# A change to a kernel

A Trainium2 kernel in raw Bass. Each change is traced through the code before it is run; then its result is given, and at the end why.

## The inputs

From the reference program:

~~~python
D_MODEL = 1024
BATCH = 1
SEQ = 256
DEPTH = 1
HEAD_DIM = 64
ATTN_HEADS = 8
ATTN_WIDTH = ATTN_HEADS * HEAD_DIM
ROPE_DIM = HEAD_DIM // 4
ROPE_THETA = 500000.0
DILATED_PATTERNS = ((128, 1), (512, 4), (2048, 16))
HG_HEADS = 4
HG_EXPAND = 128
HG_VDIM = 128
HG_KDIM = HG_HEADS * HG_EXPAND
HG_WIDTH = HG_HEADS * HG_VDIM
HG_CHUNK = 64
MIX_WIDTH = ATTN_WIDTH + HG_WIDTH
IN_SIZES = (ATTN_WIDTH, ATTN_WIDTH, ATTN_WIDTH, HG_KDIM, HG_KDIM, HG_WIDTH, HG_WIDTH)
IN_COLS = sum(IN_SIZES)
D_FF = 2816
EPS = 1e-6
NEG_INF = -1e30
DEPTH_2 = 2
CHUNK = 64
D_A = D_MODEL // 2
S5_H = 16
S5_G = D_A // S5_H
S5_P = 64
DT_MIN = 1e-3
DT_MAX = 1e-1
D_B = D_MODEL - D_A
POOL_WINDOWS = (2, 4, 8, 16)
POOL_GROUPS = len(POOL_WINDOWS)
POOL_C = D_B // POOL_GROUPS
SB_HEADS = 16
SB_HEAD_DIM = D_MODEL // SB_HEADS
SB_BLOCK = 128
N_EXPERTS = 16
N_EXPERT_GROUPS = 4
EXPERTS_PER_GROUP = N_EXPERTS // N_EXPERT_GROUPS
TOP_K = 2
D_EXPERT = 512
PLE_DIM = 256
LN_EPS = 1e-5
F32 = jnp.float32
def setup_inputs(seed=0):
    out = dict(first_inputs(seed))
    for name, value in second_inputs(seed + 1).items():
        if name != "x":
            out[name + "_2"] = value
    return out
def setup_inputs(seed=0):
    import zlib
    import numpy as np
    out = dict(_drawn_inputs(seed))
    spreads = {}
    factors = {'q_norm': 3.985,
     'k_norm': 4.227,
     's5_lambda_re_2': 64.0,
     's5_b_re_2': 3.438,
     'ffn2_norm': 3.438,
     's5_b_im_2': 6.584,
     's5_c_re_2': 2.778,
     's5_c_im_2': 3.234,
     'ln_ffn_g_2': 2.814,
     'ln_ffn_b_2': 2.954}
    for name, (base, spread) in spreads.items():
        noise = np.random.default_rng([zlib.crc32(name.encode()), seed]).standard_normal(out[name].shape)
        drawn = base * np.exp(spread * noise) if base else spread * noise
        out[name] = jnp.asarray(drawn.astype(out[name].dtype))
    for name, factor in factors.items():
        out[name] = (out[name] * factor).astype(out[name].dtype)
    return out
~~~

## The kernel

This version passes the check below. Parts that the changes do not touch are left out, as marked.

~~~python
from contextlib import ExitStack, nullcontext
import math
import numpy as np
import concourse.bass as bass
from concourse import mybir
from concourse.alu_op_type import AluOpType as ALU
F32 = mybir.dt.float32
I32 = mybir.dt.int32
F32R = mybir.dt.float32r
ACT = mybir.ActivationFunctionType
AX = mybir.AxisListType.X
T = 256
# ... lines 13 to 27 left out
    at, out = 0, {}
# ... lines 29 to 35 left out
class Signal:
# ... lines 37 to 44 left out
    def mark(self, *key, by=1):
        self.line.n += by
        self.value[key] = self.line.n
        return self.line.sem, by
    def at(self, *key):
        return self.line.sem, self.value.get(key, 1)
    def now(self):
        return self.line.sem, self.line.n
class Counting:
    def __getattr__(self, name):
        return self
    def __call__(self, *args, **kw):
        return self
    def __lt__(self, other):
        return self
    def __enter__(self):
        return self
    def __exit__(self, *args):
        return False
def build(nc, a):
    ctx = ExitStack()
    with ctx:
        base = -(-nc.sbuf_base // 512) * 512
        mem = [0]
        def place(name, at, cols, dt=F32):
            return nc.alloc_sbuf_tensor_at(name, [128, cols], dt, offset=base + 4 * at)[:, :]
        def sb(name, cols, dt=F32):
            at = mem[0]
            mem[0] += -(-cols // 16) * 16
            return place(name, at, cols, dt)
        ring = sb("ring", (RING + SPLIT) * SCOLS)
        halves = place("halves", mem[0] - (RING + SPLIT) * SCOLS, (RING + SPLIT) * SCOLS, F32R)
        xs_at = mem[0]
        Xs = sb("Xs", 2048)
# ... lines 79 to 85 stand in the diff
        PR = sb("PR", pn)
        CO = sb("CO", cn)
        SM = sb("SM", 704)
        flag = sb("flag", 16, I32)[:, 0:1]
        rwh, rwl = sb("rwh", 240, F32R), sb("rwl", 240, F32R)
        identr = sb("identr", 128, F32R)
        rest = -(-mem[0] // 128) * 128
        rest_cols = (nc.sbuf_usable_end - base) // 4 - rest
        FB = 9728
        HS, HF = place("HS", rest + FB, 1024), place("HF", rest + FB + 1024, 1024)
        HTh, HTl = place("HTh", rest + FB + 2048, 1024, F32R), place("HTl", rest + FB + 3072, 1024, F32R)
        TMP = place("TMP", rest + FB + 4096, 2048)
        n_phase = [0]
        def phase(start=0):
            n_phase[0] += 1
            at, tag = [start], f"p{n_phase[0]}_"
            def carve(cols, dt=F32):
                at[0] += cols
                assert at[0] <= rest_cols, (at, rest_cols)
                return place(f"{tag}{at[0]}", rest + at[0] - cols, cols, dt)
            carve.at = at
            return carve
        banks = [ctx.enter_context(nc.psum_tensor(f"pb{i}", [128, 512], F32)) for i in range(8)]
        def sem(name):
            return ctx.enter_context(nc.semaphore(name))
        lines = []
        def line(name):
            lines.append(Line(sem(name)))
            return lines[-1]
        def signal(name, on=None):
            return Signal(on or line(name))
# ... lines 117 to 125 left out
        XT3 = [x.rearrange("p (k t) -> p k t", k=8) for x in (XTh, XTl)]
# ... lines 127 to 132 left out
        def mm(e, out, l, r, start, stop, **kw):
            return e.matmul(out, l, r, start=start, stop=stop, **kw)
        def mm3(e, out, l, r, start, stop):
            mm(e, out, l[0], r[0], start, False)
            mm(e, out, l[0], r[1], False, False)
            return mm(e, out, l[1], r[0], False, stop)
        def both(x, f):
            return [f(y) for y in x]
# ... lines 141 to 170 left out
        for i in range(2):
# ... lines 172 to 181 left out
            first = len(plan)
            for p in range(9):
                for n in range(2):
                    if p < 8:
                        for half in range(2):
                            for x in (2 * p, 2 * p + 1):
                                plan_one((("moe", i), "w13", x, n, half), a["moe_w13"][i, x, n, half])
# ... lines 189 to 191 left out
            whole.update(range(first, len(plan)))
# ... lines 193 to 212 left out
        high, low, used = signal("w_high"), signal("w_low"), signal("w_used")
        extra = [place(f"extra{i}", at, SCOLS) for i, at in enumerate((xt_at, xt_at + 2048, rest + 11520, rest + 13568, rest + 15744, rest + 17792))]
# ... lines 215 to 225 left out
        def act_split(e, c, upto):
            for n in range(c.split, min(upto + 1, len(plan))):
                if n not in whole:
                    e.wait_ge(land[home[n]], landed[n])
                    if high_gone[n] >= 0:
                        e.wait_ge(*used.at(high_gone[n]))
                    e.copy(split_of(n)[0], raw_of(n)).then_inc(*high.mark(n))
                c.split = n + 1
        def dve_split(e, c, upto):
            for n in range(c.split, min(upto + 1, len(plan))):
                if n not in whole:
                    h, l = split_of(n)
                    e.wait_ge(*high.at(n))
                    e.tensor_tensor(l, raw_of(n), h.bitcast(F32), ALU.subtract).then_inc(*low.mark(n))
                c.split = n + 1
        def weights(e, key, **view):
            n = index[key]
            e.wait_ge(*low.at(n))
# ... lines 244 to 249 left out
        def sp_stream(e):
            for n, src in enumerate(plan):
                if gone[n] >= 0:
                    e.wait_ge(*used.at(gone[n]))
# ... lines 254 to 267 left out
        def dve_rms(e, c, key, add):
            for t in range(2):
# ... lines 270 to 276 left out
                e.wait_ge(*c.chain.now())
# ... lines 278 to 281 left out
                e.wait_ge(*c.chain.now())
# ... lines 283 to 285 left out
        def act_root(e, key, between=None):
# ... lines 287 to 292 left out
        def pe_turn(e, key, src3, ready, between=None, into=(4, 5, 6, 7)):
            for t in range(2):
                if t and between:
                    between()
                for kp in range(4):
                    if kp % 2 == 0:
                        e.wait_ge(*ready(t, kp // 2))
# ... lines 300 to 304 left out
        def act_xt(e, key, weight, into=(4, 5, 6, 7)):
            for kp in range(4):
                P = banks[into[kp]]
                e.wait_ge(*turned.at(key, kp))
                if weight is None:
                    e.copy(XTh[:, kp * 512:kp * 512 + 512], P[:, :]).then_inc(*xt_high.mark(key, kp, 0))
                else:
                    for k in range(2):
                        i = 2 * kp + k
                        e.activation(XT3[0][:, i, :], P[:, k * 256:k * 256 + 256], ACT.Copy,
                                     scale=weight[:, i:i + 1]).then_inc(*xt_high.mark(key, kp, k))
        def dve_xt(e, key, weight, into=(4, 5, 6, 7)):
            for kp in range(4):
                P = banks[into[kp]]
                if weight is None:
                    f = slice(kp * 512, kp * 512 + 512)
                    e.wait_ge(*xt_high.at(key, kp, 0))
                    e.tensor_tensor(XTl[:, f], P[:, :], XTh[:, f].bitcast(F32), ALU.subtract).then_inc(*xt_low.mark(key, kp))
                else:
                    e.wait_ge(*xt_high.at(key, kp, 1))
                    for k in range(2):
                        i = 2 * kp + k
                        r = e.scalar_tensor_tensor(XT3[1][:, i, :], P[:, k * 256:k * 256 + 256], weight[:, i:i + 1],
                                                   XT3[0][:, i, :].bitcast(F32), ALU.mult, ALU.subtract)
                    r.then_inc(*xt_low.mark(key, kp))
        acc_half, acc_part = signal("acc_half"), signal("acc_part")
        def dve_add(e, key, t, h, ready, scale_x, scale_acc, first=0):
            e.wait_ge(*ready)
            x, P = X3[:, t, h * 512:h * 512 + 512], banks[first + 2 * t + h][:, :]
            if scale_x is None:
                i = e.scalar_tensor_tensor(x, P, scale_acc, x, ALU.mult, ALU.add)
            else:
                i = e.scalar_tensor_tensor(x, x, scale_x, P, ALU.mult, ALU.add)
            i.then_inc(*x_new.mark(key, t, h))
            e.wait_ge(*x_new.now())
        def acc_done(name, last, t, h):
            return used.at(last) if t and h else acc_part.at(name, t, h)
# ... lines 342 to 360 stand in the diff
                self.key, self.groups, self.lag, self.slots = key, groups, lag, 2 * lag + 2
# ... lines 362 to 385 stand in the diff
                for c in range(2):
                    n = 2 * g + c
                    for t in range(2):
                        for h in range(2):
                            i = mm3(e, banks[2 * t + h][:, :], both(f.hT, lambda x: x[:, n % f.slots, t * 128:t * 128 + 128]),
                                    both(W, lambda x: x[:, c, h * 512:h * 512 + 512]), n == 0, False)
                i.then_inc(*used.mark(blk))
            for g in range(f.groups):
                up(2 * g)
                up(2 * g + 1)
                if f.lag <= g < f.groups - 1:
                    down(g - f.lag)
            g = f.groups - 2
            pe_finish(e, f.key, [(f.key, "w2", g), (f.key, "w2", g + 1)], lambda n: both(f.hT, lambda x: x[:, n % f.slots, :]),
                      2 * f.groups, lambda j: f.h_low.at(f.key, 2 * (g + j) + 1))
        def act_ffn(e, c, f, aside):
            for g in range(f.groups):
                if g in aside:
# ... lines 404 to 413 stand in the diff
                    e.copy(f.hT[0][:, n % f.slots, :], HF[:, s:s + 256]).then_inc(*f.h_high.mark(f.key, n))
                    act_split(e, c, blk + SPLIT)
                if f.lag <= g < f.groups - 1:
                    act_split(e, c, index[f.key, "w2", g - f.lag] + SPLIT)
        def dve_ffn(e, c, f, aside):
            for g in range(f.groups):
                if g in aside:
                    aside[g]()
# ... lines 422 to 429 stand in the diff
                    dve_split(e, c, blk + SPLIT)
                if f.lag <= g < f.groups - 1:
                    dve_split(e, c, index[f.key, "w2", g - f.lag] + SPLIT)
        ffns = [FFN(f"ffn{i}", f"f{i}_", GROUPS, 1, (HTh, HTl)) for i in (1, 2)]
        def pe_down(e, name, lhs3, groups, first=0, kcount=8, by=1, turn=0, free=None, between=None):
            for g in groups:
                blk, W = weights(e, (name, g), c=2)
                for c, t in order(2 * g + 2 == kcount):
                    k = 2 * g + c
                    if c and t == 0 and between:
                        between()
                    for h in range(2):
                        if free and k == 0:
                            e.wait_ge(*free(2 * t + h))
                        i = mm3(e, banks[first + 2 * t + h][:, :],
                                both(lhs3, lambda x: x[:, (k + turn) % kcount, t * 128:t * 128 + 128]),
                                both(W, lambda x: x[:, c, h * 512:h * 512 + 512]), k == 0, k == kcount - 1)
                    if k == kcount - 1 and t == 0:
                        i.then_inc(*acc_half.mark(name))
                i.then_inc(*used.mark(blk, by=by))
        def pe_proj(e, key, rhs3, P, fresh=None):
            blk, W = weights(e, key, k=8)
            for c in range(2):
                for k in range(8):
                    if fresh and c == 0 and k % 2 == 0:
                        e.wait_ge(*xt_low.at(fresh, k // 2))
                    i = mm3(e, P[:, c * 256:c * 256 + 256], both(W, lambda x: x[:, k, c * 128:c * 128 + 128]),
                            both(rhs3, lambda x: x[:, k, :]), k == 0, k == 7)
            i.then_inc(*used.mark(blk))
        half_done = signal("half_done")
        def pe_tok(e, name, b0, b1, fresh=None, between=None):
            for half in range(2):
                blk, W = weights(e, (name, half), k=4)
                for t, b in ((0, b0), (1, b1)):
                    for k in range(4):
                        if fresh and t == 0 and k % 2 == 0:
                            e.wait_ge(*xt_low.at(fresh, 2 * half + k // 2))
                        i = mm3(e, banks[b][:, :], both(XT3, lambda x: x[:, 4 * half + k, t * 128:t * 128 + 128]),
                                both(W, lambda x: x[:, k, :]), half == 0 and k == 0, half == 1 and k == 3)
                    if half == 1 and t == 0:
                        i.then_inc(*half_done.mark(name))
                i.then_inc(*used.mark(blk))
                if half == 0 and between:
                    between()
        def tok_done(e, name, t):
            if t == 0:
                e.wait_ge(*half_done.at(name))
            else:
                e.wait_ge(*used.at(index[name, 1]))
# ... lines 479 to 483 left out
        def act_constants(e):
            e.wait_ge(l_par, 16)
            e.copy(rwh[:, 0:128], par("rw"))
            e.activation(rwh[:, 128:240], par("rw", 0, 112), ACT.Copy, scale=0.0).then_inc(*rw_high.mark())
            e.wait_ge(l_con, 16)
            e.copy(identr, ident).then_inc(*ident_done.mark())
# ... lines 490 to 492 left out
        def dve_constants(e, c):
# ... lines 494 to 497 left out
            e.wait_ge(*c.chain.now())
# ... lines 499 to 502 left out
            e.wait_ge(*c.chain.now())
            e.reciprocal(l1, l1).then_inc(*c.chain.mark())
            e.wait_ge(*c.chain.now())
            e.tensor_tensor(lbs, l0, l1, ALU.mult).then_inc(*c.chain.mark())
            e.wait_ge(*c.chain.now())
# ... lines 508 to 511 left out
        V, HI, SHG = carve(1024), carve(1024), carve(1024)
# ... lines 513 to 645 left out
        def pe_gate(e, first, stop):
            for n in range(first, stop):
                half, t, k, part = n // 24, n // 12 % 2, n // 3 % 4, n % 3
                blk, W = index[("w_tok", 4), half], both(split_of(index[("w_tok", 4), half]), lambda x: x.rearrange("p (k n) -> p k n", k=4))
                if n % 24 == 0:
                    e.wait_ge(*low.at(blk))
                if half == 0 and k == 0 and part == 0:
                    e.wait_ge(*qk_norm.at(1, t))
                i = mm(e, banks[6 + t][:, :], XT3[part == 2][:, 4 * half + k, t * 128:t * 128 + 128], W[part == 1][:, k, :],
                       half == 0 and k == 0 and part == 0, half == 1 and k == 3 and part == 2)
                if n % 24 == 23:
                    i.then_inc(*used.mark(blk))
                elif n == 35:
                    i.then_inc(*half_done.mark(("w_tok", 4)))
        def pe_mix(e):
            pe_proj(e, ("w_hf", 0), XT3, banks[0], "mix")
            pe_proj(e, ("w_hf", 1), XT3, banks[1])
            pe_proj(e, ("w_hq", 0), XT3, banks[2])
            pe_proj(e, ("w_hq", 1), XT3, banks[3])
# ... lines 665 to 675 left out
            for i in range(10):
# ... lines 677 to 680 left out
                elif i == 3:
# ... lines 682 to 689 left out
            pe_down(e, "w_out", XT3, range(1), 2, free=lambda b: att_max.at(6 + b) if b < 2 else pt_kept.at(4 + b))
# ... lines 691 to 694 left out
            pe_down(e, "w_out", XT3, range(1, 2), 2)
            e.wait_ge(*mix_low.at("rec", 1))
            pe_finish(e, "w_out", [("w_out", 2), ("w_out", 3)], lambda k: both(XT3, lambda x: x[:, k, :]), 8, first=2)
        def act_mix(e, c):
            act_split(e, c, index["w_hf", 0] + SPLIT - 1)
            for g in range(2):
                e.wait_ge(*used.at(index["w_hf", g]))
# ... lines 702 to 713 left out
            for i in range(2):
                for half in range(2):
                    act_split(e, c, index[("w_tok", i), half] + SPLIT - 1 + (half == 0))
# ... lines 717 to 738 left out
            def turned_p(h):
# ... lines 740 to 742 left out
                e.copy(PT[h % NP], banks[4 + h % 2][:, 0:384]).then_inc(*pt_kept.mark(h))
            def values(hp):
                e.wait_ge(*att_v.at(2 * hp + 1))
                e.copy(XT3[0][:, hp, :], banks[6 + hp % 2][:, 0:256]).then_inc(*mix_high.mark("pv", hp))
            def kept_head(h):
                e.wait_ge(*att_masked.at(h))
                e.copy(ksT[:, h * 256:h * 256 + 256], banks[h % 2][:, 256:512]).then_inc(*ks_kept.mark(h))
# ... lines 750 to 759 left out
            def rec_xt():
                for hp in range(2):
                    e.wait_ge(*rec_turned.at(hp))
                    e.activation(XTh[:, (4 + 2 * hp) * 256:(6 + 2 * hp) * 256], banks[1 - hp][:, :], ACT.Copy,
# ... lines 764 to 775 left out
            e.copy(prev[:, 0:512], banks[0][:, :]).then_inc(*state_0.mark())
            act_split(e, c, index[("w_tok", 2), 1] + SPLIT)
            for i in range(12):
# ... lines 779 to 782 left out
                elif i == 3:
                    kept(4, 6, SHG, ACT.Silu)
# ... lines 785 to 792 left out
                elif i == 10:
# ... lines 794 to 797 left out
        def dve_mix(e, c):
            for g in range(2):
                dve_split(e, c, index["w_hf", g] + SPLIT)
            e.wait_ge(*lb_done.now())
# ... lines 802 to 812 left out
            e.wait_ge(*scan_done.now())
# ... lines 814 to 818 left out
            for g in range(2):
                s = E1[:, g * 512:g * 512 + 512]
                e.wait_ge(*used.at(index["w_hq", g]))
                e.tensor_tensor(s, s, banks[2 + g][:, :], ALU.mult).then_inc(*q_dec.mark(g))
                dve_split(e, c, index["w_hq", g] + SPLIT)
            for i in range(2):
                for half in range(2):
                    dve_split(e, c, index[("w_tok", i), half] + SPLIT - 1 + (half == 0))
                for t in range(2):
                    e.wait_ge(*qk_sq.at(i, t))
                    e.tensor_reduce(hs3[i][:, t, :], q4[i][:, t, :, :], AX, ALU.add).then_inc(*c.chain.mark())
                    e.wait_ge(*c.chain.now())
# ... lines 831 to 834 left out
                    e.wait_ge(*c.chain.now())
# ... lines 836 to 847 left out
            def scaled(h):
# ... lines 849 to 851 left out
                e.wait_ge(*c.chain.now())
# ... lines 853 to 855 left out
            def values(hp):
                e.wait_ge(*mix_high.at("pv", hp))
                e.tensor_tensor(XT3[1][:, hp, :], banks[6 + hp % 2][:, 0:256], XT3[0][:, hp, :].bitcast(F32),
# ... lines 859 to 865 left out
            def states(n):
# ... lines 867 to 870 left out
                else:
                    e.wait_ge(*state_n.now())
# ... lines 873 to 879 left out
            def gated():
                e.wait_ge(*rec_root.at())
                e.reciprocal(rss, rss).then_inc(*c.chain.mark())
                e.wait_ge(*c.chain.now())
# ... lines 884 to 889 left out
            def rec_xt():
                for hp in range(2):
                    f = slice((4 + 2 * hp) * 256, (6 + 2 * hp) * 256)
                    e.wait_ge(*mix_high.at("rec", hp))
                    e.scalar_tensor_tensor(XTl[:, f], banks[1 - hp][:, :], par("hgn"), XTh[:, f].bitcast(F32), ALU.mult,
# ... lines 895 to 901 left out
            for i in range(12):
# ... lines 903 to 910 left out
                elif i == 1:
                    states(1)
                    dve_split(e, c, index[("w_tok", 4), 0] + SPLIT)
                elif i == 2:
                    states(2)
                elif i == 3:
                    dve_split(e, c, index[("w_tok", 4), 1] + SPLIT)
                elif i == 9:
                    means()
                elif i == 10:
                    gated()
# ... lines 922 to 924 left out
        def pool_mix(e, c):
# ... lines 926 to 928 left out
            for i in range(2):
                for t in range(2):
# ... lines 931 to 934 left out
                    e.wait_ge(*c.chain.now())
# ... lines 936 to 943 left out
                    e.wait_ge(*c.chain.now())
                    e.tensor_tensor(x1, R[0], R[1], ALU.subtract)
                    e.tensor_tensor(x2, R[2], R[3], ALU.add).then_inc(*roped.mark(i, t))
                    e.wait_ge(*roped.now())
        mag, r4, lam_re, lam_im = small(16), small(16), small(16), small(16)
        CS5 = place("turns", rest, 2048).rearrange("p (a c q m) -> p a c q m", a=4, c=2, q=4)
        CW = place("c_powers", rest + 2048, 4096).rearrange("p (l c j h) -> p l c j h", l=4, c=2, j=16)
        c_raw = place("c_raw", rest + 6144, 1024)
        BW = [[place(f"b_power{k}{x}", rest + 6144 + 1024 * k + 512 * x, 512) for x in range(2)] for k in range(3)]
        BW.append([par("bre"), par("bim")])
        BK = [[x.rearrange("p (q n) -> p q n", q=4) for x in y] for y in BW]
        b_lanes = place("b_lanes", rest + FB, 1024).rearrange("p (c j h) -> p c j h", c=2, j=16)
        KL = place("recent", rest + FB + 2048, 2048).rearrange("p (l q n) -> p l q n", l=4, q=4)
# ... lines 957 to 972 left out
        def dve_tables(e, c):
            lre, lim = par("lre"), par("lim")
            def then(i):
                i.then_inc(*c.chain.mark())
                e.wait_ge(*c.chain.now())
# ... lines 978 to 988 left out
            e.wait_ge(*s5_cos.now())
# ... lines 990 to 1015 left out
        def dve_lam(e, c, step):
            def then(i):
                i.then_inc(*c.chain.mark())
                e.wait_ge(*c.chain.now())
# ... lines 1020 to 1034 left out
        def pool_tables(e, c):
            A, B, C, E = (TMP[:, 512 * i:512 * i + 512] for i in range(4))
            def then(i):
                i.then_inc(*c.chain.mark())
                e.wait_ge(*c.chain.now())
# ... lines 1040 to 1096 left out
        yh, yl = place("y_high", rest + FB + 5120, 1024, F32R), place("y_low", rest + FB + 1024, 1024, F32R)
        ygs = [x.rearrange("p (k t) -> p k t", k=4) for x in (yh, yl)]
        yg = place("y", rest + 8192, 1024)
        sg = place("glu", xt_at + 2048, 1024)
# ... lines 1101 to 1105 left out
        ST = place("states", rest + 6144, 2048).rearrange("p (a c q m) -> p a c q m", a=4, c=2, q=4)
        RA, RB, RW = (place(f"rot{i}", rest + 8192 + 512 * i, 512) for i in range(3))
        b_at = pr_at + po["bre"][0]
        ZZ = [place(f"decayed{i}", b_at + 512 * i, 512) for i in range(2)]
        RP, RQ = (place(f"rot_out{i}", rest + FB + 512 * i, 512) for i in range(2))
        PM = place("windows", rest + FB + 1024, 1024).rearrange("p (g c t) -> p g c t", g=4, c=2)
# ... lines 1112 to 1173 left out
        def pe_pool_mix(e):
            blk, W = weights(e, "pool_w", k=4)
            e.wait_ge(*win_low.at(1))
            for gp in range(2):
                P = banks[gp]
                for k in range(2):
                    g = 2 * gp + k
                    i = mm3(e, P[:, k * 256:k * 256 + 256], both(W, lambda x: x[:, g, :]),
                            both(ygs, lambda x: x[:, g, :]), True, True)
                i.then_inc(*(pool_mixed.mark() if gp == 0 else used.mark(blk)))
        def pe_ssm(e):
            pe_proj(e, ("ab_u", 0), XT3, banks[0], "ssm")
            pe_proj(e, ("ab_u", 1), XT3, banks[1])
# ... lines 1187 to 1196 left out
            pe_down(e, "ab_out", XT3, range(2), turn=4)
            blk, W = weights(e, "w_glu", k=4)
            e.wait_ge(*y_low.at(3))
            for mp in range(2):
                P = banks[4 + 2 * mp]
                for c in range(2):
                    m = 2 * mp + c
                    for k in range(4):
                        i = mm3(e, P[:, c * 256:c * 256 + 256], both(W, lambda x: x[:, k, m * 128:m * 128 + 128]),
                                both(ygs, lambda x: x[:, k, :]), k == 0, k == 3)
                i.then_inc(*(glu_half.mark() if mp == 0 else used.mark(blk)))
            pe_finish(e, "ab_out", [("ab_out", 2), ("ab_out", 3)], lambda k: both(XT3, lambda x: x[:, k - 4, :]), 8,
                      lambda j: cat_low.at(j))
        def act_ssm(e, c):
            e.wait_ge(*tables_done.at())
            for n in range(2):
                e.wait_ge(*used.at(index["ab_u", n]))
                e.copy(uT[:, n * 512:n * 512 + 512], banks[n][:, :]).then_inc(*in_kept.mark(n))
# ... lines 1215 to 1217 left out
            for a_ in range(2):
                r = slice(32 * a_, 32 * a_ + 32)
                e.copy(KL[r, :, :, r], banks[2][r, :].rearrange("p (q l h) -> p l q h", q=4, l=4)).then_inc(*recent_act.mark(a_))
            act_split(e, c, index["ab_v", 0] + SPLIT)
            for t in range(2):
                tok_done(e, "ab_v", t)
                e.copy(VT3[:, t, :], banks[t][:, :]).then_inc(*v_kept.mark(t))
            act_split(e, c, index["ab_v", 1] + SPLIT)
            for gp in range(2):
                e.wait_ge(*windowed.at(gp))
                e.copy(yh[:, gp * 512:gp * 512 + 512], banks[2 + gp][:, :]).then_inc(*win_high.mark(gp))
            for g in range(4):
                if g % 2 == 0:
                    e.wait_ge(*(used.at(index["pool_w"]) if g else pool_mixed.at()))
# ... lines 1232 to 1234 left out
            for q in range(4):
                e.wait_ge(*y_done.at(q))
                e.activation(yg3[:, q, :], y_bank(q), ACT.Gelu_apprx_tanh).then_inc(*y_gelu.mark(q))
                e.wait_ge(*y_gelu.now())
                e.copy(ygs[0][:, q, :], yg3[:, q, :]).then_inc(*y_high.mark(q))
# ... lines 1240 to 1242 left out
            for mp in range(2):
                dst = sg[:, mp * 512:mp * 512 + 512]
                e.wait_ge(*(used.at(index["w_glu"]) if mp else glu_half.at()))
                e.activation(dst, banks[4 + 2 * mp][:, :], ACT.Sigmoid).then_inc(*glu_sig.mark(mp))
                e.wait_ge(*glu_done.at(mp))
                e.copy(XTh[:, mp * 512:mp * 512 + 512], dst).then_inc(*cat_high.mark(mp))
            act_split(e, c, index["w_glu"] + SPLIT)
        def dve_ssm(e, c):
            def then(i):
                i.then_inc(*c.chain.mark())
                e.wait_ge(*c.chain.now())
            def unit(a_):
# ... lines 1255 to 1262 left out
                e.wait_ge(*rotated.now())
# ... lines 1264 to 1267 left out
                e.wait_ge(*decayed.now())
# ... lines 1269 to 1281 left out
            e.wait_ge(*recent_dve.now())
# ... lines 1283 to 1294 left out
            e.wait_ge(*state_re.now())
            e.wait_ge(*state_im.at(3))
            e.tensor_copy(RW[:, 0:1], RW[:, 0:1]).then_inc(*rotated.mark("all"))
            for g in range(4):
                P = banks[g // 2]
                e.wait_ge(*pool_high.at(g | 1))
                e.scalar_tensor_tensor(XT3[1][:, 4 + g, :], P[:, g % 2 * 256:g % 2 * 256 + 256], par("ps", g, 1),
                                       XT3[0][:, 4 + g, :].bitcast(F32), ALU.mult, ALU.subtract).then_inc(*pool_low.mark(g))
# ... lines 1303 to 1307 left out
            for mp in range(2):
# ... lines 1309 to 1312 left out
                e.tensor_tensor(XTl[:, f], sg[:, f], XTh[:, f].bitcast(F32), ALU.subtract).then_inc(*cat_low.mark(mp))
            dve_split(e, c, index["w_glu"] + SPLIT)
        def pool_ssm(e, c):
            e.wait_ge(*used.at(ffns[1].last))
            e.memset(KL, 0.0).then_inc(*recent_zero.mark())
            for a_ in range(4):
# ... lines 1319 to 1323 left out
                e.wait_ge(*c.chain.now())
# ... lines 1325 to 1331 left out
        moe_half, moe_end = ([sem(f"moe_{x}{i}") for i in range(2)] for x in ("half", "end"))
# ... lines 1333 to 1342 left out
        def dve_norm(e, c, i, add):
            def then(s):
                s.then_inc(*c.chain.mark())
                e.wait_ge(*c.chain.now())
# ... lines 1347 to 1380 left out
            e.wait_ge(*x_new.now())
# ... lines 1382 to 1460 left out
        def act_stick(e, c):
# ... lines 1462 to 1465 left out
            def values(g):
                for hp in (2 * g, 2 * g + 1):
                    e.wait_ge(*sb_o.at(hp))
                    e.copy(OT3[0][:, hp, :], values_bank(hp)[:, 0:256]).then_inc(*o_high.mark(hp))
            for v in range(2):
                for half in range(2):
                    act_split(e, c, index[("sb_v", v), half] + SPLIT - 1 + (half == 0))
                for t in range(2):
                    tok_done(e, ("sb_v", v), t)
                    e.copy(SV3[:, t, v * 512:v * 512 + 512], banks[4 + 2 * v + t][:, :]).then_inc(*sv_kept.mark(v, t))
            act_split(e, c, index[("sb_v", 1), 1] + SPLIT)
            for g in range(4):
                e.wait_ge(*used.at(index["sb_q", g]))
# ... lines 1479 to 1501 left out
        def dve_stick(e, c):
# ... lines 1503 to 1513 left out
            for g in range(4):
                e.wait_ge(*used.at(index["sb_k", g]))
# ... lines 1516 to 1564 left out
        scores, gated, ple_kept = signal("scores"), signal("gated"), signal("ple_kept")
# ... lines 1566 to 1571 left out
        def pe_ple_proj(e, i):
            key = "stick" if i else "ssm"
            n, W = weights(e, ("p", i), k=2)
            blk, V = weights(e, (("ple_proj", i), 0), k=2)
# ... lines 1576 to 1584 left out
            j.then_inc(*used.mark(blk, by=2))
# ... lines 1586 to 1590 left out
        def act_ple_last(e, i):
            e.wait_ge(*used.at(index[("ple_proj", i), 0]))
            e.copy(ple[:, 1536:2048], banks[3][:, :]).then_inc(*ple_kept.mark(i))
# ... lines 1594 to 1607 left out
        def act_logits(e, i):
            e.wait_ge(*logits.at(i))
            e.copy(LGT[0:16, :], banks[0][0:16, 0:256]).then_inc(*logits_kept.mark(i))
# ... lines 1611 to 1613 left out
        def dve_router(e, c, i):
            def then(j):
                j.then_inc(*c.chain.mark())
                e.wait_ge(*c.chain.now())
# ... lines 1618 to 1646 left out
            e.tensor_tensor(g3, g3, wsum.unsqueeze(2).to_broadcast([128, 2, 16]), ALU.mult).then_inc(*gated.mark(i))
        def pe_places(e, i):
            P = banks[0]
            mask2 = mask.rearrange("p (t e) -> p t e", t=2)
            e.wait_ge(*gated.at(i))
# ... lines 1652 to 1657 left out
        def dve_places(e, c, i):
            def then(j):
                j.then_inc(*c.chain.mark())
                e.wait_ge(*c.chain.now())
# ... lines 1662 to 1700 left out
        def act_before_moe(e, c, i):
# ... lines 1702 to 1705 left out
            e.copy(XNr, Xs).then_inc(*x_copied.mark(i))
            for b in (0, 1, 3, 2):
                if b == 0:
                    e.wait_ge(*acc_half.at(("ple_gate", i)))
                elif b == 3:
                    e.wait_ge(*used.at(index[("ple_gate", i), 3]))
                e.activation(gate_sig[:, b * 512:b * 512 + 512], banks[4 + b][:, :], ACT.Sigmoid).then_inc(*ple_gate.mark(i, b))
            for q, b in enumerate((0, 1, 3, 2)):
                e.wait_ge(*first_gathered.at(i, q))
                e.copy(XG[0][:, q * 512:q * 512 + 512], banks[4 + b][:, :]).then_inc(*first_kept.mark(i, q))
        def dve_before_moe(e, c, i):
# ... lines 1717 to 1720 left out
            e.wait_ge(*gated.at(i))
            e.tensor_copy(gate_parts[:, :, 0:16], g3).then_inc(*c.chain.mark())
            e.wait_ge(*c.chain.now())
# ... lines 1724 to 1730 left out
            for b in (0, 1, 3, 2):
                dst = ple[:, b * 512:b * 512 + 512]
                x = X3[:, b // 2, (b % 2) * 512:(b % 2) * 512 + 512]
                e.wait_ge(*ple_gate.at(i, b))
                e.tensor_tensor(dst, dst, gate_sig[:, b * 512:b * 512 + 512], ALU.mult).then_inc(*ple_mul.mark(i, b))
                e.wait_ge(*ple_mul.now())
                e.scalar_tensor_tensor(x, x, ALPHA, dst, ALU.mult, ALU.add).then_inc(*ple_added.mark(i, b))
# ... lines 1738 to 1742 left out
            e.wait_ge(*c.chain.now())
# ... lines 1744 to 1768 left out
        def pe_slots(e, s):
            i = s.i
            def up(p, n, half):
                U = banks[5 + n]
                if half == 0 and p:
                    e.wait_ge(*s.mul.at(p - 1, n))
                    if n == 0 and p % 2 == 0:
                        e.wait_ge(*s.x_kept.at(p // 2, 3))
                elif p == 0 and n == 0:
                    e.wait_ge(*first_kept.at(i, 2 * half + 1))
                blk = [whole_weights(e, (s.key, "w13", x, n, half)) for x in experts(p)]
                for k in range(4):
                    for x in range(2):
# ... lines 1782 to 1785 left out
                        if k == 3:
                            j.then_inc(*used.mark(blk[x][0]))
            def turn(p, n):
                e.wait_ge(*s.mul.at(p, n))
# ... lines 1790 to 1796 left out
            def down(p, h):
# ... lines 1798 to 1801 left out
                else:
                    e.wait_ge(*s.h_kept.at(p, 1))
                    if p == 7:
                        e.wait_ge(*s.mul.at(7, 1))
# ... lines 1806 to 1809 left out
                blk = [whole_weights(e, (s.key, "w2", x, h)) for x in experts(p)]
                for c in range(4):
# ... lines 1812 to 1814 left out
                    for x in range(2):
                        r = slice(64 * x, 64 * x + 64)
                        j = mm(e, D[r, :], HT4[p % 2][:, c, r], blk[x][1][:, c, :], c == 0, c == 3)
                        if c == 3:
                            j.then_inc(*used.mark(blk[x][0]))
# ... lines 1820 to 1876 left out
        def act_slots(e, c, s):
            i = s.i
            def silu(p, n):
                e.wait_ge(*used.at(index[s.key, "w13", 2 * p + 1, n, 1]))
                if p:
                    e.wait_ge(*s.mul.at(p - 1, n))
                e.activation(SL[n], banks[5 + n][:, 0:256], ACT.Silu).then_inc(*s.silu.mark(p, n))
            def kept(p, n):
                e.wait_ge(*s.turned.at(p, n))
                e.copy(HT4[p % 2][:, 2 * n:2 * n + 2, :], banks[7][:, 0:256]).then_inc(*s.h_kept.mark(p, n))
            def high(p, h):
                e.wait_ge(*used.at(index[s.key, "w2", 2 * p + 1, h]))
# ... lines 1889 to 1893 left out
            for q in (1, 3):
                e.wait_ge(*s.spread_t.at(q))
                e.copy(SG3[:, 2 * q:2 * q + 2, :], banks[q][:, :]).then_inc(*s.spread_a.mark(q))
# ... lines 1897 to 1909 left out
        def dve_slots(e, c, s):
            i = s.i
            def mul(p, n):
                e.wait_ge(*s.silu.at(p, n))
                if p:
                    e.wait_ge(*s.turned.at(p - 1, n))
                e.tensor_tensor(HM[n], SL[n], banks[5 + n][:, 256:512], ALU.mult).then_inc(*s.mul.mark(p, n))
# ... lines 1917 to 1919 left out
            def low(p, h):
# ... lines 1921 to 1948 left out
        def pe_dense(e, f):
            i = f.i
            g3 = gat.rearrange("p (t e) -> p t e", t=2)
            def up(p, n):
# ... lines 1953 to 1956 left out
                for x in range(2):
                    blk = [whole_weights(e, (f.key, "w13", 2 * p + x, n, half)) for half in range(2)]
# ... lines 1959 to 1962 left out
                j.then_inc(*used.mark(blk[1][0], by=4))
            def down(p, h):
                e.wait_ge(*f.h.at(p, 1))
                for x in range(2):
                    blk, W = whole_weights(e, (f.key, "w2", 2 * p + x, h))
# ... lines 1968 to 1973 left out
                    j.then_inc(*used.mark(blk))
# ... lines 1975 to 2007 left out
            e.wait_ge(*used.now())
            e.sem_inc(moe_half[i], 1)
            e.sem_inc(moe_end[i], 1)
        def act_dense(e, c, f):
# ... lines 2012 to 2014 left out
            for ep in range(8):
                e.wait_ge(*f.rows.at(ep))
                e.copy(GG[:, 512 * ep:512 * ep + 512], banks[4 + (ep + 1) % 4][:, :]).then_inc(*f.gates.mark(ep))
            for p in range(8):
                for n in range(2):
                    e.wait_ge(*used.at(index[f.key, "w13", 2 * p + 1, n, 1]))
# ... lines 2021 to 2026 left out
                    j.then_inc(*f.silu.mark(p, n))
        def dve_dense(e, c, f):
# ... lines 2029 to 2034 left out
            for p in range(8):
                for n in range(2):
                    e.wait_ge(*f.silu.at(p, n))
                    for x in range(2):
                        j = e.tensor_tensor(SD[x], SD[x], banks[5 + 2 * x][:, :], ALU.mult)
                    j.then_inc(*f.mul.mark(p, n))
                    e.wait_ge(*f.mul.now())
                    e.wait_ge(*f.gates.at(p))
                    if n == 0 and p >= 2:
                        e.wait_ge(*used.at(index[f.key, "w2", 2 * p - 3, 1]))
# ... lines 2045 to 2244 left out
    for n, key in (("bre", "s5_b_re_2"), ("bim", "s5_b_im_2")):
# ... lines 2246 to 2252 left out
    for key in ("s5_c_re_2", "s5_c_im_2"):
# ... lines 2254 to 2260 left out
    for key in ("s5_b_re_2", "s5_b_im_2"):
# ... lines 2262 to 2313 left out
~~~

## The check

Each version is built for the chip and then run in the instruction-level simulator with its race detector on. The run must end, and the outputs must be finite and agree with the reference within bounds. A version can fail by a data race, a semaphore race, a deadlock, NaN or inf, wrong values, a read of memory that it has not written, or a refusal by the build. The simulator fills memory that was never written with NaN and refuses most reads of bytes that still belong to an earlier tile. The race detector takes semaphore waits and drains, with what follows from them, as order. Queue order serves between TensorE's matmuls and transposes, except in the row-tile case below; on another engine it does not order a compute instruction's write after an earlier compute instruction's read, whatever the distance. It also counts as data races, when nothing orders them, two engines on one PSUM bank and 32-partition quadrant, reads included; two matmuls from different row tiles of one tiling mode into one bank and quadrant; and two Pool instructions in which different Q7 cores both read or both write the same 16 partitions, the cores being counted from each operand's start partition. A wait on an engine's compute instruction covers its earlier compute instructions. Most reads of SBUF or PSUM bytes last written under another tensor's name are refused, padding included.

## Change 1, to the kernel above

~~~diff
--- before.py
+++ after.py
@@ -79,7 +79,9 @@
         XN = sb("XN", 2048)
         XNr = place("XNr", mem[0] - 2048, 2048, F32R)
         xt_at = mem[0]
-        XTh, XTl = sb("XTh", 2048, F32R), sb("XTl", 2048, F32R)
+        XTb = sb("XTb", 4096, F32R)
+        XTh, XTl = XTb[:, 0:2048], XTb[:, 2048:4096]
+        XHL = XTb.rearrange("p (z k t) -> p z k t", z=2, k=8)
         po, pn = offsets(PARAMS)
         co, cn = offsets(CONSTS)
         pr_at = mem[0]
@@ -342,19 +344,20 @@
         def pe_finish(e, name, keys, lhs, n, ready=None, first=0):
             blk = [index[key] for key in keys]
             W = [both(split_of(b), lambda x: x.rearrange("p (c n) -> p c n", c=2)) for b in blk]
-            for t, h in ((0, 0), (0, 1), (1, 0), (1, 1)):
-                for j in range(len(keys)):
-                    if t == 0 and h == 0:
-                        e.wait_ge(*low.at(blk[j]))
-                        if ready:
-                            e.wait_ge(*ready(j))
-                    for c in range(2):
-                        k = n - 2 * len(keys) + 2 * j + c
-                        i = mm3(e, banks[first + 2 * t + h][:, :], both(lhs(k), lambda x: x[:, t * 128:t * 128 + 128]),
-                                both(W[j], lambda x: x[:, c, h * 512:h * 512 + 512]), False, k == n - 1)
-                    if t and h:
-                        i.then_inc(*used.mark(blk[j]))
-                if not (t and h):
+            last = len(keys) - 1
+            steps = [(0, h, j) for j in range(last + 1) for h in range(2)] + [(1, h, j) for h in range(2) for j in range(last + 1)]
+            for t, h, j in steps:
+                if t == 0 and h == 0:
+                    e.wait_ge(*low.at(blk[j]))
+                    if ready:
+                        e.wait_ge(*ready(j))
+                for c in range(2):
+                    k = n - 2 * len(keys) + 2 * j + c
+                    i = mm3(e, banks[first + 2 * t + h][:, :], both(lhs(k), lambda x: x[:, t * 128:t * 128 + 128]),
+                            both(W[j], lambda x: x[:, c, h * 512:h * 512 + 512]), False, k == n - 1)
+                if t and h:
+                    i.then_inc(*used.mark(blk[j]))
+                elif j == last:
                     i.then_inc(*acc_part.mark(name, t, h))
         class FFN:
             def __init__(self, key, tag, groups, lag, HT):
@@ -362,24 +365,28 @@
                 self.hT = both(HT, lambda x: x.rearrange("p (s t) -> p s t", s=self.slots))
                 self.silu, self.mul = signal(tag + "silu"), signal(tag + "mul")
                 self.h_high, self.h_low = signal(tag + "h_high"), signal(tag + "h_low")
+                self.gated, self.low_part, self.summed = signal(tag + "gated"), signal(tag + "low_part"), signal(tag + "summed")
                 self.last = index[key, "w2", groups - 1]
             def freed(self, n):
                 return index[self.key, "w2", (n - self.slots) // 2]
         def order(last):
             return ((0, 0), (1, 0), (0, 1), (1, 1)) if last else ((0, 0), (0, 1), (1, 0), (1, 1))
+        def up_bank(n, half):
+            return banks[4 + n % 2 * 2 + half][:, :]
         def pe_ffn(e, f):
             def up(n):
                 blk, W = weights(e, (f.key, "w13", n), k=8)
                 W = both(W, lambda x: x.rearrange("p k (c f) -> p k c f", c=2))
-                if n >= 4:
-                    e.wait_ge(*f.mul.at(f.key, n - 4))
                 for half in range(2):
+                    if n >= 2:
+                        e.wait_ge(*f.summed.at(f.key, n - 2, half))
+                    P = up_bank(n, half)
                     for k in range(8):
                         if n == 0 and half == 0 and k % 2 == 0:
                             e.wait_ge(*xt_low.at(f.key, k // 2))
-                        i = mm3(e, banks[4 + n % 4][:, half * 256:half * 256 + 256], both(W, lambda x: x[:, k, half, :]),
-                                both(XT3, lambda x: x[:, k, :]), k == 0, k == 7)
-                i.then_inc(*used.mark(blk))
+                        mm(e, P.rearrange("p (z t) -> p z t", z=2), W[0][:, k, half, :], XHL[:, :, k, :], k == 0, False)
+                        i = mm(e, P[:, 0:256], W[1][:, k, half, :], XT3[0][:, k, :], False, k == 7)
+                    i.then_inc(*(used.mark(blk) if half else f.gated.mark(f.key, n)))
             def down(g):
                 blk, W = weights(e, (f.key, "w2", g), c=2)
                 e.wait_ge(*f.h_low.at(f.key, 2 * g + 1))
@@ -404,10 +411,14 @@
                     aside[g]()
                 for n in (2 * g, 2 * g + 1):
                     blk, s = index[f.key, "w13", n], n % 4 * 256
-                    e.wait_ge(*used.at(blk))
-                    if n >= 4:
-                        e.wait_ge(*f.mul.at(f.key, n - 4))
-                    e.activation(HS[:, s:s + 256], banks[4 + n % 4][:, 0:256], ACT.Silu).then_inc(*f.silu.mark(f.key, n))
+                    for half, dst in ((0, HS), (1, HF)):
+                        e.wait_ge(*(used.at(blk) if half else f.gated.at(f.key, n)))
+                        if half:
+                            if n >= 4:
+                                e.wait_ge(*f.h_low.at(f.key, n - 4))
+                        e.copy(dst[:, s:s + 256], up_bank(n, half)[:, 256:512]).then_inc(*f.low_part.mark(f.key, n, half))
+                    e.wait_ge(*f.summed.at(f.key, n, 0))
+                    e.activation(HS[:, s:s + 256], HS[:, s:s + 256], ACT.Silu).then_inc(*f.silu.mark(f.key, n))
                     e.wait_ge(*f.mul.at(f.key, n))
                     if n >= f.slots:
                         e.wait_ge(*used.at(f.freed(n)))
@@ -422,8 +433,12 @@
                 for n in (2 * g, 2 * g + 1):
                     blk, s = index[f.key, "w13", n], n % 4 * 256
                     hs, hf = HS[:, s:s + 256], HF[:, s:s + 256]
+                    for half, dst in ((0, hs), (1, hf)):
+                        e.wait_ge(*f.low_part.at(f.key, n, half))
+                        e.tensor_tensor(dst, up_bank(n, half)[:, 0:256], dst, ALU.add).then_inc(*f.summed.mark(f.key, n, half))
                     e.wait_ge(*f.silu.at(f.key, n))
-                    e.tensor_tensor(hf, hs, banks[4 + n % 4][:, 256:512], ALU.mult).then_inc(*f.mul.mark(f.key, n))
+                    e.wait_ge(*f.summed.now())
+                    e.tensor_tensor(hf, hs, hf, ALU.mult).then_inc(*f.mul.mark(f.key, n))
                     e.wait_ge(*f.h_high.at(f.key, n))
                     e.tensor_tensor(f.hT[1][:, n % f.slots, :], hf, f.hT[0][:, n % f.slots, :].bitcast(F32),
                                     ALU.subtract).then_inc(*f.h_low.mark(f.key, n))
~~~

### Trace

1. Hunks in order.
- Hunk 1: `XTh`, `XTl` become the two halves of one tensor `XTb` [128, 4096] F32R; new view `XHL` (z=2, k=8, t=256).
- Hunk 2: `pe_finish` reorders its (t, h, j) loop; banks `first+2t+h`, signals `low`, `used`, `acc_part`, `ready`.
- Hunk 3: new signals `gated`, `low_part`, `summed` per FFN; `up_bank(n, half)` = bank 4 + 2(n%2) + half; `up` issues two matmuls per k, waits `summed(n-2, half)`, marks `gated` or `used`.
- Hunk 4: `act_ffn` copies columns 256:512 of each up bank into `HS`/`HF`, then runs Silu in place on `HS`.
- Hunk 5: `dve_ffn` adds columns 0:256 into `hs`/`hf`, then multiplies `hf = hs*hf`.

2. Hunk 1. `mem` grows by 4096 as before, so the addresses are unchanged: high half at `xt_at`, low half at `xt_at + 2048`. Every write to `XTh`/`XTl` now carries the name `XTb`, and the read through `XHL` uses that name. The aliases `extra0`, `extra1` and `glu` cover the same bytes as before, and `act_xt`/`dve_xt` rewrite all 2048 columns of each half before an FFN. `XHL[:, :, k, :]` steps 2048 elements along z, inside the 4096-element row. Six more semaphores are taken; the Trainium skill (Trainium Architecture — The Big Picture) gives 256 per core, and the total cannot be formed from the printed lines.

3. Hunk 2. With two keys, `steps` = (0,0,0), (0,1,0), (0,0,1), (0,1,1), (1,0,0), (1,0,1), (1,1,0), (1,1,1). The waits on `low` and `ready(j)` come at (0,0,0) and (0,0,1), each before the first use of its j. `acc_part` is marked at (0,0,1), (0,1,1), (1,0,1), and `used` at (1,1,0), (1,1,1), the last reads of each block. The order of marks is unchanged. Each bank still sees k ascending. After `acc_part(0,0)` no matmul returns to bank `first`, so the VectorE read meets no TensorE write there.

4. Hunk 3, the matmuls. The wide one has output [128, 2, 256] = 512 fp32, one full bank, and gives Wh·Xh in columns 0:256 and Wh·Xl in 256:512. The narrow one adds Wl·Xh into 0:256. Only k=0 of the wide one has start set. The Trainium skill (PSUM — Partial Sum Buffer) states that this flag clears the written bits of the whole bank on the quadrants written, and that later matmuls add where the bit is set; the wide matmul sets all 512 columns, so both streams accumulate. `stop` falls on the narrow matmul only; the same page says the last flag has no effect on hardware. The sum of both column halves equals the three `mm3` terms.

5. Does `up(n)` overwrite a bank still being read? Banks: n=0 uses 4, 5; n=1 uses 6, 7; n=2 returns to 4, 5. Readers are the ScalarE copy (`low_part(n, half)`) and the VectorE add, which waits `low_part` and marks `summed(n, half)`. TensorE waits `summed(n-2, half)`, which covers both, and the two readers are serial on the bank. For n=0 of the first FFN, half 0 waits `xt_low` for kp 0..3, the last VectorE reads of banks 4 to 7 in `dve_xt`, but bank 4 is written after kp=0 only, which is its own reader. Banks 5, 6, 7 are written after all four waits. With groups = 2816/256 = 11, n=21 uses banks 6, 7 and waits `summed(19, half)`.

6. Hunk 4, write into `HS` at half 0. `e.copy(HS[s], ...)` for n=4 (s=0) waits only `gated(n)`. The last reader of that slot is the VectorE multiply of n=0, marked `mul(0)`. The removed wait was `f.mul.at(f.key, n - 4)`. The kept line `e.wait_ge(*f.mul.at(f.key, n))` ran on ScalarE in trip 0 and in every trip since, so the multiply of n-4 is complete. ScalarE's own Silu of n-4 read and wrote the slot; the multiply waited `silu(n-4)`, so that order follows as well.

7. Write into `HF` at half 1. Last accesses to the slot in trip n-4: the multiply's write, the ScalarE copy to `hT[0]` (`h_high`), and the VectorE subtract (`h_low`). The new wait `h_low(n-4)` covers the subtract, which waited `h_high(n-4)`, so ScalarE's own earlier read is ordered too. For n<4 in the second FFN the earlier users of `HS`/`HF` bytes lie in other phases; these writes now come after `gated(0)` and `used(w13 0)`, slightly earlier than before. The `HS` write loses only half 1's matmuls, the `HF` write moves from VectorE to ScalarE, and both follow `xt_low` of this FFN, which covers all earlier VectorE work. The `aside` callbacks and the users of `b_lanes` (at `rest + FB`) are left out.

8. Silu in place waits `summed(n, 0)`, which followed `low_part(n, 0)`: the copy's write and the add's write are both complete before the read. The add at half 1 touches `hf` only and runs beside Silu without overlap.

9. Hunk 5. Each add has one PSUM input and one SBUF input, which is legal, and reads `dst` after `low_part(n, half)`. The multiply waits `silu(n)` for `hs` and `summed.now()`, the count after the half 1 add of this trip (2n+2), for `hf`. The subtract waits `h_high(n)`, which followed `mul(n)`. The write to `hT[1]` is still covered through `h_high(n)`, behind `used.at(f.freed(n))`.

10. Is there a cycle? TensorE `up(2)` needs `summed(0, half)`, which needs `low_part(0, half)`, which needs `gated(0)` and `used(w13 0)`, all from `up(0)`. With lag 1 the order is up0, up1, up2, up3, down0, up4, up5, down1. `up(3)` needs `summed(1, half)`: ScalarE trip 1 starts after trip 0, including `act_split(blk + SPLIT)`, whose waits name blocks `SPLIT` places earlier if `high_gone` follows the number of split slots; its definition is left out. In trip n the split waits on `used` of a block no later than w13 n, already waited on in that trip. The end-of-group split for g=1 waits on at most w2 0, issued before `up(4)`. Trip n=4 waits `freed(4)` = w2 0 (slots = 4), also before `up(4)`. `up(6)` follows down1 and needs `summed(4)`, whose ScalarE trip needs nothing later than `up(4)`. VectorE mirrors this. The `aside[g]()` bodies are left out; they now must finish within two up steps of TensorE rather than four.

11. Semaphore counts. Each new signal has one incrementing engine in queue order: `gated` TensorE, `low_part` ScalarE, `summed` VectorE, at most 44 increments. `used` keeps one mark per block.

12. Weighing. No fault follows from the printed lines. The riskiest new access is the ScalarE copy into `HF[s]` over bytes read in trip n-4, closed by `e.wait_ge(*f.h_low.at(f.key, n - 4))`. The remaining doubts are the unseen `aside` bodies under the tighter TensorE wait, the semaphore total, and a group whose 256:512 columns get no stop flag. The forecast is a pass.

Verdict before the run: it passes the check (chance of passing: 77 in 100).

### Result

The version passed the check. It also gave the right result on a Trainium2 chip.

## Why change 1 passed

A near version read memory that it had not written, or went out of bounds:

~~~text
RuntimeError: Attempt to read data for sbuf tensor XHL_56 (id: 13) accessed memory that's potentially conflicting with
  - XTh_54 (line 70, 
~~~

From that version to this one (the hunks that bear on the fault; 4 others are left out):

~~~diff
--- before.py
+++ after.py
@@ -80,6 +80,7 @@
         XNr = place("XNr", mem[0] - 2048, 2048, F32R)
         xt_at = mem[0]
-        XTh, XTl = sb("XTh", 2048, F32R), sb("XTl", 2048, F32R)
-        XHL = place("XHL", xt_at, 4096, F32R).rearrange("p (z k t) -> p z k t", z=2, k=8)
+        XTb = sb("XTb", 4096, F32R)
+        XTh, XTl = XTb[:, 0:2048], XTb[:, 2048:4096]
+        XHL = XTb.rearrange("p (z k t) -> p z k t", z=2, k=8)
         po, pn = offsets(PARAMS)
         co, cn = offsets(CONSTS)
~~~

The weakest place was the new wide matmul in `up`, which reads the high and low halves through one operand, `XHL[:, :, k, :]`. `act_xt` and `dve_xt` write those bytes as `XTh` and `XTl`. The check's rule decides the case: most reads of bytes last written under another tensor's name are refused, this matmul's among them, whatever waits stand before it.

The passing version keeps one name: `XTb = sb("XTb", 4096, F32R)`, with `XTh, XTl = XTb[:, 0:2048], XTb[:, 2048:4096]` as slices and `XHL = XTb.rearrange(...)` as a view. Writer and reader are then the same tensor, and the waits on `xt_low.at(f.key, k // 2)` give the order.

The near version built `XHL` with `place("XHL", xt_at, 4096, F32R)`, a third tensor laid over `XTh` and `XTl` and, in the printed code, only read. Its message names that pair: a read of `XHL_56` in conflict with `XTh_54`. The message does not print the instruction; it is likely the first wide matmul of `up(0)`. Both versions use the same 4096 columns from `xt_at`, so that refusal likely concerns names only; no chip run of the near version is shown.

The `HF` slot reuse is held by `e.wait_ge(*f.h_low.at(f.key, n - 4))`, and bank reuse by `f.summed.at(f.key, n - 2, half)`.

The trace in hindsight. Step 2 decided it: all writes through `XTh` and `XTl` and the `XHL` read carry the name `XTb`. Steps 5 to 7 closed the race risks. Step 12 ranked the `HF` copy as riskiest, while the near version's fault lay at the `XHL` read.

Step 5's 11 groups was a guess, since `GROUPS` is left out. Steps 7 and 10 rested on left-out lines (`aside`, `high_gone`, the users of `b_lanes`). The pass settles the `aside` bodies under the tighter TensorE wait and the six extra semaphores. The pass in the simulator also settles the columns 256:512 that get no stop flag.

To carry over. When a change reads two adjacent SBUF buffers through one wider operand, check that the view and the writers are slices of one allocated tensor; the check refuses most reads through a separately placed tensor where the bytes were last written under another tensor's name.
